# A change to a kernel

A Trainium2 kernel in raw Bass. Each change is traced through the code before it is run; then its result is given, and at the end why.

## The inputs

From the reference program:

~~~python
D_MODEL = 2048
BATCH = 1
SEQ = 256
DEPTH = 2
GRID_W = 64
CTX_LEN = 256
D_MLSTM = D_MODEL // 2
N_MLSTM_HEADS = 4
MLSTM_HEAD_DIM = D_MLSTM // N_MLSTM_HEADS
MLSTM_CHUNK = 64
QK_CONV = 3
N_DIR = 2
D_POOL = D_MODEL - D_MLSTM
POOL_WINDOWS = (2, 4, 8, 16)
N_POOL_GROUPS = len(POOL_WINDOWS)
POOL_GROUP_DIM = D_POOL // N_POOL_GROUPS
N_GATE = 2 * N_DIR * N_MLSTM_HEADS
N_IN_EVEN = 5 * D_MLSTM + N_GATE + 2 * D_POOL
EVEN_SPLITS = (D_MLSTM, 2 * D_MLSTM, 3 * D_MLSTM, 4 * D_MLSTM, 5 * D_MLSTM,
               5 * D_MLSTM + N_GATE, 5 * D_MLSTM + N_GATE + D_POOL)
D_SGU = D_MODEL
N_SGU_HEADS = 8
SGU_HEAD_DIM = D_SGU // N_SGU_HEADS
SGU_CHUNK = 128
N_IN_ODD = 3 * D_SGU
N_EVEN = (DEPTH + 1) // 2
N_ODD = DEPTH // 2
DEEPNORM_ALPHA = (2.0 * DEPTH) ** 0.25
DEEPNORM_BETA = (8.0 * DEPTH) ** -0.25
LN_EPS = 1e-5
DEPTH_2 = 1
PLE_DIM = 256
RMS_EPS = 1e-6
N_HEADS = 16
QK_NOPE_DIM = 128
QK_ROPE_DIM = 64
V_HEAD_DIM = 128
QK_HEAD_DIM = QK_NOPE_DIM + QK_ROPE_DIM
def setup_inputs(seed=0):
    out = dict(first_inputs(seed))
    for name, value in second_inputs(seed + 1).items():
        if name != "x":
            out[name + "_2"] = value
    return out
def setup_inputs(seed=0):
    import zlib
    import numpy as np
    out = dict(_drawn_inputs(seed))
    spreads = {}
    factors = {'ctx': 2.855,
     'conv_qk': 2.719,
     'b_igate': 64.0,
     'mh_norm_g': 5.963,
     'pool_scale': 4.221,
     'sgu_ln_g': 4.774,
     'sgu_ln_b': 7.933,
     'b_sp': 3.501,
     'b_gate_2': 8.0,
     'q_norm_2': 4.816,
     'kv_norm_2': 3.941,
     'b_rg_a_2': 64.0,
     'b_rg_x_2': 64.0,
     'ple_norm_2': 26.025,
     'conv_b_2': 5.63,
     'ffn_norm_2': 2.923}
    for name, (base, spread) in spreads.items():
        noise = np.random.default_rng([zlib.crc32(name.encode()), seed]).standard_normal(out[name].shape)
        drawn = base * np.exp(spread * noise) if base else spread * noise
        out[name] = __import__('jax').numpy.asarray(drawn.astype(out[name].dtype))
    for name, factor in factors.items():
        out[name] = (out[name] * factor).astype(out[name].dtype)
    return out
~~~

## The kernel

This version passes the check below. Parts that the changes do not touch are left out, as marked.

~~~python
from contextlib import ExitStack
import numpy as np
import concourse.bass as bass
from concourse import mybir
F32 = mybir.dt.float32
F32R = mybir.dt.float32r
U32 = mybir.dt.uint32
F16 = mybir.dt.float16
ALU = mybir.AluOpType
ACT = mybir.ActivationFunctionType
AX = mybir.AxisListType.X
P = 128
T = 256
# ... lines 14 to 20 left out
NH = 4
ALPHA = 4.0 ** 0.25
LN_EPS = 1e-5
RMS_EPS = 1e-6
ROW = 64
PAD = 8
ROWP = ROW + 2 * PAD
# ... lines 28 to 32 left out
GR = 4
NG = KC // GR
# ... lines 35 to 104 left out
    for name, pattern, iters, tiles, eng in STAGES:
        s = Stage()
        s.name, s.pattern, s.iters, s.tiles, s.eng = name, pattern, iters, tiles, eng
# ... lines 108 to 130 left out
def program(nc, A, out):
    with ExitStack() as ctx:
# ... lines 133 to 147 left out
        cond = fixed("cond", [P, KC, 2], F32)
        mrow = fixed("mrow", [64, T], F32)
        erow = fixed("erow", [64, T], F32)
        acol = fixed("acol", [P, 2, 4, 4], F32)
# ... lines 152 to 156 left out
        def zone(name, kb, shape, dt=F32):
            off = z0 + int(kb * KB)
            assert off + int(np.prod(shape[1:])) * 4 <= nc.sbuf_usable_end, (name, off)
            return place(name, shape, dt, off)
        bank = [ctx.enter_context(nc.psum_tensor(f"bank{i}", [P, 512], F32)) for i in range(8)]
        sems = {}
        def S(name):
            if name not in sems:
                sems[name] = ctx.enter_context(nc.semaphore(name))
            return sems[name]
# ... lines 167 to 175 left out
        ident, ones = C("ident"), C("ones")
        def bc(ap, n):
            return ap.unsqueeze(1).to_broadcast([ap.shape[0], n, ap.shape[1]])
        def flat(ap):
            return ap.rearrange("p a b -> p (a b)")
        xl = [zone("xl_hi", 0, [P, KC, T], F32R), zone("xl_lo", 16, [P, KC, T], F32R)]
        xc = [zone("xc_hi", 32, [P, KC, T], F32R), zone("xc_lo", 48, [P, KC, T], F32R)]
# ... lines 183 to 190 stand in the diff
        gt = zone("gate_t", 102, [64, 512])
        gw = zone("gate_w", 104, [64, 512])
        gp = zone("gate_p", 106, [64, 512])
        gq = zone("gate_q", 108, [64, 512])
        sigo = zone("sig_o", 32, [P, 8, T])
# ... lines 196 to 208 stand in the diff
        hsq = zone("h_square", 117.25, [P, T])
        arow = zone("ada_rows", 114, [4, 2, 512])
        ch = zone("cond_parts", 110, [P, KC, 4], F32R)
# ... lines 212 to 285 left out
        def _(sp):
            sp.dma_start(cond[:], A["cond"]).then_inc(S("cond_in"), 16)
# ... lines 288 to 319 left out
            sp.wait_ge(S("out_done"), 16 * NG)
# ... lines 321 to 333 left out
        def _(pool):
# ... lines 335 to 343 left out
            for s in ORDER[1:]:
                if s.npi:
                    def body(it, last):
                        for j in range(s.npi):
# ... lines 348 to 351 left out
                            for f in range(2):
                                b = (2 * (s.n0 + j) + f) % NBUF
                                pool.wait_ge(hi_done, 2 * n + f + 1)
                                pool.tensor_tensor(lb[b][:], ring[slot][:, f * HALF:(f + 1) * HALF],
                                                   hb[b][:].bitcast(F32), ALU.subtract).then_inc(lo_done, 1)
# ... lines 357 to 364 left out
        def _(pe):
            def moving_ready(name, g):
# ... lines 367 to 370 left out
                else:
                    pe.wait_ge(S(done + "_dve"), uses * (NG - n) + g - n + 1)
            def n_unit(s, movs, per_tile, it, j):
                n_tiles = s.tiles // len(movs)
                n = s.n0 + j + it * s.npi
                for f in range(2):
                    b = (2 * (s.n0 + j) + f) % NBUF
                    pe.wait_ge(lo_done, 2 * n + f + 1)
                    for i in range(8 * f, min(8 * f + 8, n_tiles * per_tile)):
# ... lines 380 to 383 left out
                        if k == 0:
                            pe.wait_ge(tile_free[s.eng], s.base + tile[-1] + 1 + it * (s.npi * s.tiles))
# ... lines 386 to 421 left out
            def feature_sum(src, dst, ready, value, done):
                n = src.shape[1]
                for k in range(n):
                    if k % GR == 0 and (k == 0 or n == KC):
                        pe.wait_ge(S(ready), value + k // GR)
                    mm = pe.matmul(dst, ones, src[:, k, :], start=(k == 0), stop=(k == n - 1))
                mm.then_inc(S(done), 1)
            def acc_sum(dst, value, done):
                pe.wait_ge(S("h_acc"), value)
                pe.matmul(dst, ones, hacc[:], start=True, stop=True).then_inc(S(done), 1)
# ... lines 432 to 446 left out
            def ada_turn(g):
                pe.wait_ge(S("ada_rows"), 2 * g + 2)
                if g:
                    pe.wait_ge(S("mod_ready"), g)
                for b in range(2):
                    for c in range(GR):
                        mm = pe.matmul(bank[6][:, 4 * (b * GR + c):4 * (b * GR + c) + 4],
                                       arow[:, b, c * P:(c + 1) * P], ident[0:4, 0:4],
                                       start=True, stop=True, skip_group_check=True)
                mm.then_inc(S("ada_cols"), 1)
            def both_sets(dst, w, b, i, mvs, k, first, last):
                for w_, x in ((w[0], 0), (w[0], 1), (w[1], 0)):
                    for m, mv in enumerate(mvs):
                        mm = pe.matmul(dst[:, m * T:(m + 1) * T], w_[b][:, (i % 8) * P:(i % 8 + 1) * P], mv[x][:, k, :],
                                       start=(first and w_ is w[0] and x == 0 and m == 0), stop=(last and w_ is w[1]),
                                       skip_group_check=True)
# ... lines 463 to 465 left out
            for n, (kind, g, i) in enumerate(FIRST):
                for gt_ in range(NG):
# ... lines 468 to 488 left out
            def v_transposes(i):
# ... lines 490 to 493 left out
                pe.wait_ge(S("v_tok"), i + 1)
                for t in range(4):
                    mm = pe.transpose(bank[6][:, t * P:(t + 1) * P],
                                      vst[:, i % 4, 1 - t // 2, (t % 2) * P:(t % 2 + 1) * P], ident)
                mm.then_inc(S("vt_done"), 1)
            v_transposes(0)
# ... lines 500 to 520 stand in the diff
            pe.wait_ge(tile_free["D"], TILES + PLAN["poolw"].td)
            for g in range(4):
                for j in range(2):
                    for k in range(2):
                        i = (g * 2 + k) * 2 + j
                        mv = upad[:, 2 * g + k, :].rearrange("p (r c) -> p r c", r=4)[:, :, PAD:PAD + ROW]
# ... lines 527 to 541 stand in the diff
                for t in range(4):
                    for c in range(2):
                        mm = pe.matmul(bank[5 + t // 2][:, (t % 2) * T:(t % 2 + 1) * T],
                                       kk[:, 2 * hd + c, t * P:(t + 1) * P], qq[:, 2 * hd + c, :],
                                       start=(c == 0), stop=(c == 1), skip_group_check=True)
                mm.then_inc(S("scores_done"), 1)
            def prob_value(i):
# ... lines 549 to 587 stand in the diff
            run("v1", [xl])
            acc_sum(bank[5][:, 0:T], 2, "lnv_sum")
            feature_sum(sq1, bank[6][:, 0:T], "lnv_in", 1, "lnv_sum")
            run("u1", [xl], mid=(1, lambda: ada_sum(4)))
            pe.wait_ge(S("v1_norm"), NG)
            for g in range(8):
                if g >= 2:
                    pe.wait_ge(S("v1_tok"), g - 1)
                for i in range(4):
                    j = 4 * g + i
                    mm = pe.transpose(bank[5 + g % 2][:, i * P:(i + 1) * P], vf[:, j % 16, (j // 16) * P:(j // 16 + 1) * P],
                                      ident)
# ... lines 600 to 606 stand in the diff
                    pe.wait_ge(S("sgu_read"), c - 3)
                for t in range(2):
                    mm = pe.matmul(b[:, t * P:(t + 1) * P], vt1[:, t, c * P:(c + 1) * P],
                                   w[:, (c // 2) * P:(c // 2 + 1) * P], start=True, stop=True, skip_group_check=True)
# ... lines 611 to 632 left out
            for g in range(8):
                if g >= 2:
                    pe.wait_ge(S("v2_tok"), g - 1)
                for i in range(4):
                    j = 4 * g + i
                    mm = pe.transpose(bank[5 + g % 2][:, i * P:(i + 1) * P], v2f[:, j % 16, (j // 16) * P:(j // 16 + 1) * P], ident)
# ... lines 639 to 667 left out
            def att_values(hd):
# ... lines 669 to 673 left out
                pe.matmul(bank[5 + hd % 2][:, P:T], vt2[:, 1, hd * P:(hd + 1) * P], ptt[hd % 2][:, T:T + P],
                          start=False, stop=True, skip_group_check=True).then_inc(S("att_o"), 1)
# ... lines 676 to 688 left out
            for c in range(KC):
# ... lines 690 to 692 left out
                ma = pe.matmul(b[:, 0:T], wa[:, c * P:(c + 1) * P], xcv[:, c, :], start=True, stop=True,
                               skip_group_check=True)
                mx_ = pe.matmul(b[:, T:2 * T], wx[:, c * P:(c + 1) * P], xcv[:, c, :], start=True, stop=True,
                                skip_group_check=True)
# ... lines 697 to 771 left out
        def _(act):
            def hi(n, place):
                slot, loads, n_static = place
                act.wait_ge(slot_loaded[slot], 16 * loads)
                for f in range(2):
                    b = (2 * n_static + f) % NBUF
                    act.wait_ge(half_done, 2 * n + f + 1)
                    act.activation(hb[b][:], ring[slot][:, f * HALF:(f + 1) * HALF], ACT.Copy).then_inc(hi_done, 1)
# ... lines 780 to 792 left out
            def by_group(dst, src, func, ready, before, done):
                for g in range(NG):
                    act.wait_ge(S(ready), before + g + 1)
                    act.activation(flat(dst[:, g * GR:(g + 1) * GR, :]), flat(src[:, g * GR:(g + 1) * GR, :]), func
                                   ).then_inc(S(done), 1)
            roots = [0]
            def root(ap):
                roots[0] += 1
                act.preload_act_table(ACT.Sqrt)
                act.wait_ge(S("var_ready"), roots[0])
                act.activation(ap, ap, ACT.Sqrt).then_inc(S("root_done"), 1)
            def run(name, evac=None, first=(), mid=None, table=None):
                s = PLAN[name]
                if table is not None:
                    act.preload_act_table(table)
# ... lines 808 to 820 left out
                return t[:, bass.ds(i, 1), :].rearrange("p a t -> p (a t)")
# ... lines 822 to 828 stand in the diff
                act.activation(arow[:, b, :], bank[4 + b][0:4, :], ACT.Copy).then_inc(S("ada_rows"), 1)
            def x_hi(g):
                for m, (pair, src) in enumerate(((xl, tl_), (xc, tc_))):
                    act.wait_ge(S("xm_tmp"), 2 * g + m + 1)
                    act.activation(flat(pair[0][:, g * GR:(g + 1) * GR, :]), flat(src[:, g * GR:(g + 1) * GR, :]), ACT.Copy
                                   ).then_inc(S("xm_hi"), 1)
            for n in range(NFIRST + 1):
                for g in range(NG):
# ... lines 837 to 851 left out
            run("gates")
# ... lines 853 to 859 stand in the diff
                    act.wait_ge(S("h1_ready"), 1)
                act.activation(flat(h[:]), flat(h[:]), ACT.Copy, scale=ALPHA).then_inc(S(f"ax{i}"), 1)
# ... lines 862 to 878 stand in the diff
                    act.activation(flat(hq[:]), flat(hs[:, 2 * g:2 * g + 2, :]), ACT.Square
                                   ).then_inc(S("hn_sq"), 1)
                if i >= 4 and i % 2 == 0:
                    root(hr[:, (i - 4) // 2, :])
            by_group(xl[0], y0, ACT.Copy, "y0", 0, "y0_hi")
# ... lines 884 to 886 left out
            by_group(xl[0], tx, ACT.Copy, "xm1_tmp", 0, "xm1_hi")
# ... lines 888 to 890 left out
            run("u1", lambda i, ps: act.activation(at_chunk(uu, i), ps, ACT.Copy))
            run("z1", lambda i, ps: act.activation(at_chunk(zz, i), ps, ACT.Silu), table=ACT.Silu)
            by_group(yh[0], uu, ACT.Copy, "y1", 0, "y1_hi")
# ... lines 894 to 896 left out
            def rms(i):
                if i in (1, 3):
                    by_group(rq, h, ACT.Square, "h_ready", (i // 2) * NG, "rms_in")
                root(rstd[:])
                if i < 4:
                    by_group(xl[0], rt, ACT.Copy, "rms_t", (i - 1) * NG, "n2_hi")
            rms(1)
            act.dma_start(con2[:], A["con2"]).then_inc(S("con2_in"), 16)
            def c_square(i, a, b, dst):
                act.wait_ge(S("c_evac"), i)
                act.activation(flat(csq[:, dst:dst + b - a, :]), flat(cr[:, a:b, :]), ACT.Square).then_inc(S("csq"), 1)
            def c_hi(i, a, b, dst):
                act.wait_ge(S("c_norm"), i)
                act.activation(flat(cn[0][:, dst:dst + b - a, :]), flat(cr[:, a:b, :]), ACT.Copy).then_inc(S("cn_hi"), 1)
# ... lines 911 to 918 left out
            def o_hi(hd):
                act.wait_ge(S("att_o"), hd + 1)
                act.activation(oh[0][:, hd, :], bank[5 + hd % 2][:, 0:T], ACT.Copy).then_inc(S("o_hi"), 1)
            for hd in range(HEADS):
                act.wait_ge(S("att_max"), hd + 1)
                for t, a, n in ((1, 0, T), (0, T, P)):
                    act.activation(sm[hd % 2][:, a:a + n], sm[hd % 2][:, a:a + n], ACT.Exp,
                                   bias=mx[:, 2 * (hd % 4) + t:2 * (hd % 4) + t + 1],
# ... lines 927 to 934 left out
            act.activation(lam_s[:], lam_s[:], ACT.Exp, scale=-1.0).then_inc(S("lam_exp"), 1)
            for c in range(KC):
# ... lines 937 to 941 left out
                act.activation(xr[:, c, :], b[:, 0:T], ACT.Sigmoid, bias=V("b_ra", c)).then_inc(S("rg_r"), 1)
                if c >= 2:
                    act.wait_ge(S("ix_used"), c - 1)
                act.activation(rw[:, c % 2, :], b[:, T:2 * T], ACT.Sigmoid, bias=V("b_rx", c)).then_inc(S("rg_used"), 1)
            def decay():
                act.wait_ge(S("la_ready"), 1)
                act.activation(flat(xr[:]), flat(la[:]), ACT.Exp).then_inc(S("a_ready"), 1)
            def tanh():
                act.wait_ge(S("a_ready"), 1)
                act.activation(flat(la[:]), flat(la[:]), ACT.Tanh).then_inc(S("a_ready"), 1)
            def mult_root():
                act.wait_ge(S("m2_ready"), 1)
                act.activation(flat(la[:]), flat(la[:]), ACT.Sqrt).then_inc(S("mult_ready"), 1)
# ... lines 955 to 971 left out
            def gate_exp():
                act.wait_ge(S("topk_done"), 1)
                act.activation(flat(bv[:].rearrange("p t h k -> p t (h k)")),
                               flat(bv[:].rearrange("p t h k -> p t (h k)")), ACT.Exp).then_inc(S("gate_e"), 1)
# ... lines 976 to 1001 left out
            act.activation(flat(pt_r[:, 0, :, :]), flat(pt_x[:]), ACT.Copy).then_inc(S("p_hi"), 1)
# ... lines 1003 to 1006 left out
        def _(dve):
            seq_sem = S("dve_seq")
            seq = [0, 0]
            def go(ins):
                seq[0] += 1
                return ins.then_inc(seq_sem, 1)
            def sync():
                dve.wait_ge(seq_sem, seq[1] + seq[0])
# ... lines 1015 to 1081 left out
            def lo(pair, src, hi_name, value, done):
                dve.wait_ge(S(hi_name), value)
                dve.tensor_tensor(pair[1], src, pair[0].bitcast(F32), ALU.subtract).then_inc(S(done), 1)
# ... lines 1085 to 1100 left out
            def inv_sqrt(dst, total, n, eps):
                go(dve.tensor_scalar(dst, total, 1.0 / n, eps, ALU.mult, ALU.add))
                event("var_ready")
                dve.wait_ge(S("root_done"), events["var_ready"])
                go(dve.reciprocal(dst, dst)); sync()
            def group(t, g):
                return t[:, g * GR:(g + 1) * GR, :]
            def layer_norm(x, total, sum_sem, centred, each, name, scaled=None):
                dve.wait_ge(S(sum_sem), 1)
                for g in range(NG):
                    dve.scalar_tensor_tensor(group(x, g), bc(total[0][:, 0:T], GR), -1.0 / D, group(x, g),
                                             ALU.mult, ALU.add).then_inc(S(centred), 1)
                dve.wait_ge(S(centred), NG)
                dve.wait_ge(S(sum_sem), 2)
                inv_sqrt(rstd[:], total[1][:, 0:T], D, LN_EPS)
                for g in range(NG):
                    go(dve.tensor_tensor(group(x, g), group(x, g), bc(rstd[:], GR), ALU.mult)); sync()
                    for c in range(g * GR, (g + 1) * GR):
                        each(c)
                    event(name)
# ... lines 1121 to 1130 left out
            def acc_done(s):
                dve.wait_ge(tile_free["D"], TILES + s.td + s.npi * s.iters * s.tiles)
                event("h_acc")
            def event(name):
                sync()
                dve.memset(tick[:], 0.0).then_inc(S(name), 1)
                dve.wait_ge(S(name), events.setdefault(name, 0) + 1)
                events[name] += 1
            events = {}
            for i, (sem_, n) in enumerate(((half_done, NBUF), (tile_free["D"], TILES), (tile_free["A"], TILES),
# ... lines 1141 to 1147 stand in the diff
                if g == 0:
                    dve.wait_ge(S("vec_in"), 16)
                for b, first, one in ((0, 16, 1.0), (1, 0, 0.0)):
                    cols = bank[6][:, 16 * b:16 * b + 16].rearrange("p (c s) -> p c s", s=4)
                    part = mod[:, first + GR * g:first + GR * (g + 1), :]
                    bias = V("ada_b", first + GR * g, GR).unsqueeze(2).to_broadcast([P, GR, 2])
                    go(dve.scalar_tensor_tensor(part, cols[:, :, 0:2], one, bias, ALU.add, ALU.add)); sync()
                    go(dve.tensor_tensor(part, cols[:, :, 2:4], part, ALU.add))
                event("mod_ready")
                for x, s, tmp, name in ((h, 0, tl_, "x_in"), (tc_, 1, tc_, "ctx_in")):
# ... lines 1158 to 1161 left out
                    event("xm_tmp")
            def x_lo(g):
                for m, (pair, src) in enumerate(((xl, tl_), (xc, tc_))):
                    lo([group(pair[0], g), group(pair[1], g)], group(src, g), "xm_hi", 2 * g + m + 1, "xm_lead")
            for n in range(NFIRST + 1):
                for g in range(NG):
# ... lines 1168 to 1171 left out
                for f in range(2 if n < NFIRST else 0):
                    b = (2 * n + f) % NBUF
                    dve.wait_ge(hi_done, 2 * n + f + 1)
                    dve.tensor_tensor(lb[b][:], ring[n % RING][:, f * HALF:(f + 1) * HALF], hb[b][:].bitcast(F32),
                                      ALU.subtract).then_inc(lo_done, 1)
            dve.wait_ge(half_done, NBUF + 2 * NFIRST)
            dve.wait_ge(S("xm_lead"), 2 * NG)
# ... lines 1179 to 1192 left out
            go(dve.scalar_tensor_tensor(gt[:], gf[:], -1.0, gf[:], ALU.mult, ALU.max))
            event("gate_abs")
# ... lines 1195 to 1201 stand in the diff
                    ada(sv, j, 0)
                dve.wait_ge(half_done, NBUF + 2 * (sv.n0 + j) + 2)
# ... lines 1204 to 1214 left out
            go(dve.tensor_tensor(gf[:], gf[:], gq[:], ALU.subtract))
            go(dve.memset(gp[:], 0.0)); sync()
            def scan(dst, src, other, op, init):
                go(dve.tensor_tensor_scan(dst[0:4, :], src[0:4, :], other[0:4, :], init, op, op))
                go(dve.tensor_tensor_scan(dst[32:36, T - 1::-1], src[32:36, T - 1::-1], other[32:36, T - 1::-1],
                                          init, op, op)); sync()
                go(dve.tensor_tensor_scan(dst[32:36, 2 * T - 1:T - 1:-1], src[32:36, 2 * T - 1:T - 1:-1],
# ... lines 1222 to 1235 stand in the diff
                go(dve.tensor_scalar(at(dst, i, a, a + T), ps, vcol(name, 8 + i), None, ALU.mult)); sync()
                go(dve.scalar_tensor_tensor(at(dst, i, a + 1, a + T), ps[:, 0:T - 1], vcol(name, i),
# ... lines 1238 to 1245 stand in the diff
                    ada(s, j, it)
                    dve.wait_ge(half_done, NBUF + 2 * (s.n0 + j + it * s.npi) + 2)
                    for m in range(2):
                        conv3("conv_k", kk, it * s.npi + j, bank[(s.t0 + 2 * j + m) % TILES][:, 0:T], T - m * T
                              ).then_inc(tile_free["D"], 1)
                    if j < 3:
# ... lines 1252 to 1257 stand in the diff
            ada_only("zm")
            dve.wait_ge(half_done, NBUF + 2 * PLAN["q"].n0)
# ... lines 1260 to 1264 left out
            dve.wait_ge(S("ada_sum"), 3)
# ... lines 1266 to 1271 stand in the diff
                go(dve.tensor_tensor(pa[:, :, 1:80], u[:, :, 0:79], u[:, :, 1:80], ALU.add)); sync()
# ... lines 1273 to 1277 left out
                go(dve.tensor_tensor(oth[:, :, 0:ROW], res[:, :, PAD:PAD + ROW],
                                     bc(C("invcnt", g * ROW, (g + 1) * ROW), 8), ALU.mult)); sync()
                go(dve.tensor_tensor(u[:, :, PAD:PAD + ROW], oth[:, :, 0:ROW], u[:, :, PAD:PAD + ROW], ALU.subtract))
                sync()
            event("pooled")
# ... lines 1283 to 1287 left out
            event("yp_done")
# ... lines 1289 to 1321 stand in the diff
                for b in range(2):
                    go(dve.scalar_tensor_tensor(a[:, 2 * b:2 * b + 2, :],
                                                bank[5 + b][:].rearrange("p (t q) -> p t q", t=2), 1.0 / 16,
# ... lines 1325 to 1341 stand in the diff
                x = hs[:, 2 * g:2 * g + 2, :]
                dve.wait_ge(S("root_done"), value)
                go(dve.reciprocal(hr[:, g, :], hr[:, g, :])); sync()
                go(dve.tensor_tensor(x, x, bc(hr[:, g, :], 2), ALU.mult)); sync()
                for c in (2 * g, 2 * g + 1):
                    go(dve.scalar_tensor_tensor(silm[:, c, :], hs[:, c, :], V("mh_g", c), silm[:, c, :],
                                                ALU.mult, ALU.mult))
                if g % 2:
# ... lines 1350 to 1362 stand in the diff
                    head_gate((i - 2) // 2)
                if i >= 4 and i % 2 == 0:
                    head_out((i - 4) // 2, value)
            for g in range(2):
                event("y0")
# ... lines 1368 to 1390 left out
            event("h1_ready")
# ... lines 1392 to 1401 left out
            for g in range(8):
                dve.wait_ge(S("v1_tp"), g + 1)
                dve.tensor_copy(vt1[:, g // 4, (g % 4) * 512:(g % 4 + 1) * 512], bank[5 + g % 2][:]
# ... lines 1405 to 1411 stand in the diff
                b_sp = slot_sp[:, HALF + (c // 2) * P:HALF + (c // 2 + 1) * P]
                dve.wait_ge(S("sgu_done"), c + 1)
                dve.tensor_tensor(vst1[:, c % 2, :].rearrange("p (n t) -> p n t", n=2),
                                  bank[4 + c % 4][:, 0:T].rearrange("p (n t) -> p n t", n=2), bc(b_sp, 2), ALU.add
# ... lines 1416 to 1424 left out
            for g in range(NG):
# ... lines 1426 to 1429 left out
                event("y1")
# ... lines 1431 to 1438 left out
            def normed(i, g, dst, name):
                dve.wait_ge(S("rms_sum"), i)
                inv_sqrt(rstd[:], bank[0 if i == 3 else 7][:, 0:T], D, RMS_EPS)
                def body(c):
                    go(dve.scalar_tensor_tensor(at(dst, c), at(h, c), vcol(g, c), rstd[:], ALU.mult, ALU.mult))
# ... lines 1444 to 1448 left out
            def c_ready(n):
                dve.wait_ge(tile_free["D"], TILES + PLAN["cc"].td + n)
                event("c_evac")
            def c_norm(i, bk, a, n, name):
# ... lines 1453 to 1457 left out
                event("c_norm")
# ... lines 1459 to 1540 left out
            def conv4(i, ps, _):
                x = at(xcv, i)
                go(dve.tensor_scalar(x, ps, vcol("conv_w", 48 + i), vcol("conv_b", i), ALU.mult, ALU.add)); sync()
                for j in (2, 1, 0):
                    ins = dve.scalar_tensor_tensor(at(xcv, i, 3 - j, T), ps[:, 0:T - 3 + j], vcol("conv_w", 16 * j + i),
# ... lines 1546 to 1628 left out
            for t in range(2):
# ... lines 1630 to 1636 left out
                dst = gg[:, t, 2, :, :]
# ... lines 1638 to 1675 left out
            for r in range(2):
                def hot_2(i, k, r=r):
                    dve.tensor_tensor(oe[k][:], places[:, r * I2:(r + 1) * I2, :],
                                      bc(picked[:, 1, bass.ds(i * TG, TG)], I2), ALU.is_equal).then_inc(S("hot_2"), 1)
# ... lines 1680 to 1769 left out
def layout(a):
# ... lines 1771 to 1854 left out
    cond = np.ascontiguousarray(np.stack([columns(a["c"][0]), columns(a["c_ctx"])], 2))
# ... lines 1856 to 1869 left out
~~~

## The check

Each version is built for the chip and then run in the instruction-level simulator with its race detector on. The run must end, and the outputs must be finite and agree with the reference within bounds. A version can fail by a data race, a semaphore race, a deadlock, NaN or inf, wrong values, a read of memory that it has not written, or a refusal by the build. The simulator fills memory that was never written with NaN and refuses most reads of bytes that still belong to an earlier tile.

## Change 1, to the kernel above

~~~diff
--- before.py
+++ after.py
@@ -183,8 +183,8 @@
         tc_ = zone("tmp_ctx", 66, [P, KC, T])
         tl_ = zone("tmp_lat", 82, [P, KC, T])
         kk = zone("k0", 66, [P, 8, 512])
-        vv = zone("v0", 82, [P, 4, 1024])
-        qq = zone("q0", 98, [P, 8, T])
+        vv = zone("v0", 82, [P, 4, NH, 257])
+        qq = zone("q0", 98.0625, [P, 8, T])
         vst = zone("vstage", 66, [P, 4, 2, T])
         gi = zone("gate_i", 98, [64, 512])
         gf = zone("gate_f", 100, [64, 512])
@@ -196,13 +196,13 @@
         y0 = zone("y0", 40, [P, KC, T])
         silm, silp = y0[:, 0:8, :], y0[:, 8:16, :]
         upad = zone("u_pad", 56, [P, 8, 4 * ROWP])
-        ps_ = [zone("pool_a", 106, [P, 8, ROWP]), zone("pool_b", 108.5, [P, 8, ROWP])]
+        ps_ = [zone("pool_a", 106.0625, [P, 8, ROWP]), zone("pool_b", 108.5625, [P, 8, ROWP])]
         pt = [zone("probs0", 0, [P, 4, T]), zone("probs1", 4, [P, 4, T])]
         hs = zone("h_sum", 8, [P, 8, T])
-        ebc = [zone("ebc0", 16, [P, T]), zone("ebc1", 17, [P, T])]
-        dn = zone("dn", 18, [P, T])
-        dn2 = zone("dn2", 19, [P, T])
-        ht = zone("h_tmp", 20, [P, 2, T])
+        mb = zone("m_rows", 16, [P, 2 * NH, T])
+        hk = [zone("h_tok0", 24, [P, 2, T]), zone("h_tok1", 26, [P, 2, T])]
+        ecol = zone("e_cols", 112, [P, 2, 2, NH])
+        dcol = zone("den_cols", 112.0625, [P, 2, 2])
         hq = zone("h_sq", 106, [P, 2, T])
         hr = zone("h_rstd", 108, [P, 4, T])
         hacc = zone("h_acc", 116.25, [P, T])
@@ -500,21 +500,35 @@
             pe.wait_ge(S("v_lead"), 8)
             run("v", [xl, xc], extra=lambda it, j: v_transposes(j + 1))
             ada_sum(0)
-            pe.wait_ge(S("a_rows"), 1)
+            pe.wait_ge(S("gate_rows"), 1)
             for d in range(2):
                 for t in range(4):
                     mm = pe.matmul(bank[5][:, (d * 4 + t) * 4:(d * 4 + t) * 4 + 4],
                                    gi[:, t * P:(t + 1) * P], ident[0:64, 32 * d:32 * d + 4],
                                    start=True, stop=True, skip_group_check=True)
-            mm.then_inc(S("a_cols"), 1)
+            mm.then_inc(S("gate_cols"), 1)
             run("k", [xl, xc], extra=lambda it, j: v_transposes(j + 5) if j < 3 else None)
             ada_sum(1)
+            pe.wait_ge(S("rows_ready"), 1)
+            for d in range(2):
+                for t in range(2):
+                    at_ = 32 + (d * 2 + t) * 4
+                    mm = pe.matmul(bank[5][:, at_:at_ + 4], erow[:, t * P:(t + 1) * P],
+                                   ident[0:64, 32 * d:32 * d + 4], start=True, stop=True, skip_group_check=True)
+            mm.then_inc(S("gate_cols"), 1)
             run("q", [xl])
             run("o", [xl])
             run("zm", [xl])
             run("up", [xl])
             ada_sum(2)
             run("zp", [xl])
+            pe.wait_ge(S("mod_ready"), NG + 1)
+            for i in range(2 * NH):
+                pick = ident[0:64, 32 * (i % 2) + i // 2:32 * (i % 2) + i // 2 + 1].to_broadcast([64, P])
+                mm = pe.matmul(bank[4 + i // 2][:, (i % 2) * T:(i % 2 + 1) * T], pick, mrow[:], start=True, stop=True,
+                               skip_group_check=True)
+                if i % 2:
+                    mm.then_inc(S("bc_done"), 1)
             w = slot_wait("poolw")
             pe.wait_ge(S("pooled"), 1)
             pe.wait_ge(tile_free["A"], TILES + PLAN["poolw"].ta)
@@ -527,15 +541,6 @@
                         mm = pe.matmul(bank[g][:, j * T:(j + 1) * T], w[:, i * P:(i + 1) * P], mv,
                                        start=(k == 0), stop=(k == 1), skip_group_check=True)
             mm.then_inc(plain_done, 1)
-            def gates_bc(i):
-                hd, d = i // 2, i % 2
-                if i >= 1:
-                    pe.wait_ge(S("bc_used"), i)
-                for r, row in enumerate((mrow, erow)):
-                    pick = ident[0:64, 32 * d + hd:32 * d + hd + 1].to_broadcast([64, P])
-                    mm = pe.matmul(bank[7][:, r * T:(r + 1) * T], pick, row[:], start=True, stop=True,
-                                   skip_group_check=True)
-                mm.then_inc(S("bc_done"), 1)
             def scores(hd):
                 if hd >= 1:
                     pe.wait_ge(S("probs_ready"), 2 * hd)
@@ -549,39 +554,47 @@
                 hd, d = i // 2, i % 2
                 pe.wait_ge(S("probs_ready"), i + 1)
                 if i >= 2:
-                    pe.wait_ge(S("num_used"), i - 1)
-                order = [(0, 0, T), (1, 0, T), (2, 0, T), (3, P, T)] if d == 0 else \
-                        [(0, 0, T), (1, 0, T), (3, 0, T), (2, 0, P)]
-                num, den = bank[2 * (i % 2)], bank[2 * (i % 2) + 1]
-                for c in range(3):
-                    for n, (t, a, b) in enumerate(order):
-                        dst = den[:, a:b] if c == 2 else num[:, c * T + a:c * T + b]
-                        lhs = ones if c == 2 else vv[:, t, hd * 256 + c * P:hd * 256 + (c + 1) * P]
-                        mm = pe.matmul(dst, lhs, pt[i % 2][:, t, a:b], start=(n == 0), stop=(n == 3),
-                                       skip_group_check=True)
+                    pe.wait_ge(S("h_half") if d == 0 else S("h_tok"), hd)
+                for c in range(2):
+                    tiles = ([0, 1, 2], [0, 1, 2, 3])[c] if d == 0 else ([0, 1, 3, 2], [0, 1, 3])[c]
+                    for n, t in enumerate(tiles):
+                        mm = pe.matmul(bank[2 * (i % 2) + c][:, 0:257], pt[i % 2][:, t, c * P:(c + 1) * P], vv[:, t, hd, :],
+                                       start=(n == 0), stop=(n == len(tiles) - 1), skip_group_check=True)
                 mm.then_inc(S("num_done"), 1)
-            pe.wait_ge(S("rows_ready"), 1)
-            pe.wait_ge(S("k_silu"), 1)
-            pe.wait_ge(S("q_silu"), 1)
-            pe.wait_ge(S("v_tok"), 8 + 1)
-            pe.wait_ge(S("yp_done"), 1)
-            gates_bc(0)
-            scores(0)
+            def turn_head(g):
+                pe.wait_ge(S("h_tok"), g + 1)
+                if g:
+                    pe.wait_ge(S("hn_in"), g)
+                for c in range(2):
+                    for t in range(2):
+                        mm = pe.transpose(bank[4][:, c * T + t * P:c * T + (t + 1) * P], hk[g % 2][:, t, c * P:(c + 1) * P],
+                                          ident)
+                mm.then_inc(S("h_turned"), 1)
             def head_sum(g, r):
                 pe.wait_ge(S("hn_in") if r == 0 else S("hn_sq"), g + 1)
+                if r == 0 and g:
+                    pe.wait_ge(S("var_ready"), g)
                 for c in range(2):
-                    mm = pe.matmul(bank[4][:, r * T:(r + 1) * T], ones, hs[:, 2 * g + c, :] if r == 0 else hq[:, c, :],
+                    mm = pe.matmul(bank[7][:, r * T:(r + 1) * T], ones, hs[:, 2 * g + c, :] if r == 0 else hq[:, c, :],
                                    start=(c == 0), stop=(c == 1), skip_group_check=True)
                 mm.then_inc(S("hn_sum"), 1)
-            for i in range(2 * NH + 2):
-                if i + 1 < 2 * NH:
-                    gates_bc(i + 1)
+            pe.wait_ge(S("qk_silu"), 2)
+            pe.wait_ge(S("v_tok"), 8 + 1)
+            pe.wait_ge(S("scan_in"), 2)
+            pe.wait_ge(S("bc_kept"), NH)
+            scores(0)
+            pe.wait_ge(S("yp_done"), 1)
+            for i in range(2 * NH + 3):
                 if i % 2 == 1 and i // 2 + 1 < NH:
                     scores(i // 2 + 1)
                 if i < 2 * NH:
                     prob_value(i)
-                if i >= 2:
-                    head_sum((i - 2) // 2, i % 2)
+                if i >= 2 and i % 2 == 0 and (i - 2) // 2 < NH:
+                    turn_head((i - 2) // 2)
+                if i >= 3 and i % 2:
+                    head_sum((i - 3) // 2, 0)
+                if i >= 4 and i % 2 == 0:
+                    head_sum((i - 4) // 2, 1)
             run("out0", [xl], extra=lambda it, j: ada_sum(3) if j == 14 else None)
             acc_sum(bank[5][:, 0:T], 1, "ln0_sum")
             feature_sum(sq0, bank[6][:, 0:T], "ln0_in", 1, "ln0_sum")
@@ -600,7 +613,7 @@
                 mm.then_inc(S("v1_tp"), 1)
             w = slot_wait("wsp")
             pe.wait_ge(S("v1_tok"), 8)
-            pe.wait_ge(S("mod_g1"), 1)
+            pe.wait_ge(S("mod_ready"), NG + 2)
             for c in range(KC):
                 b = bank[4 + c % 4]
                 if c >= 4:
@@ -822,7 +835,7 @@
             act.wait_ge(S("cond_in"), 16)
             act.activation(flat(cond[:]), flat(cond[:]), ACT.Silu).then_inc(S("cond_ready"), 1)
             act.wait_ge(S("cond_ready"), 1)
-            act.activation(ch[:, :, 0:2], cond[:], ACT.Copy).then_inc(S("cond_hi"), 1)
+            act.activation(ch[:, :, 0:2], cond[:], ACT.Copy).then_inc(S("cond_ready"), 1)
             act.wait_ge(S("init"), 1)
             s0 = PLAN["first"]
             def ada_row(b):
@@ -853,7 +866,7 @@
             act.wait_ge(S("gate_abs"), 1)
             act.activation(gw[:], gt[:], ACT.Exp, scale=-1.0).then_inc(S("gate_exp"), 1)
             run("v")
-            act.wait_ge(S("m_rows"), 1)
+            act.wait_ge(S("gate_rows"), 2)
             act.activation(erow[:], erow[:], ACT.Exp, scale=-1.0).then_inc(S("rows_ready"), 1)
             def alpha_x(i):
                 if i:
@@ -862,17 +875,40 @@
             run("k", first=(lambda: alpha_x(0),))
             run("q")
             act.wait_ge(tile_free["D"], TILES + PLAN["q"].td)
-            act.activation(flat(kk[:]), flat(kk[:]), ACT.Silu).then_inc(S("k_silu"), 1)
+            act.activation(flat(kk[:]), flat(kk[:]), ACT.Silu).then_inc(S("qk_silu"), 1)
             act.wait_ge(tile_free["D"], TILES + PLAN["o"].td)
-            act.activation(flat(qq[:]), flat(qq[:]), ACT.Silu).then_inc(S("q_silu"), 1)
+            act.activation(flat(qq[:]), flat(qq[:]), ACT.Silu).then_inc(S("qk_silu"), 1)
             run("o", lambda i, ps: act.activation(at_chunk(sigo, i), ps, ACT.Sigmoid), table=ACT.Sigmoid)
             run("zm", lambda i, ps: act.activation(at_chunk(silm, i), ps, ACT.Silu), table=ACT.Silu)
             run("up")
             run("zp", lambda i, ps: act.activation(at_chunk(silp, i), ps, ACT.Silu), table=ACT.Silu)
+            act.preload_act_table(ACT.Exp)
+            for b in range(NH):
+                act.wait_ge(S("bc_done"), b + 1)
+                act.activation(flat(mb[:, 2 * b:2 * b + 2, :]), bank[4 + b][:], ACT.Copy).then_inc(S("bc_kept"), 1)
+            act.wait_ge(S("bc_kept"), NH)
+            act.wait_ge(S("scan_in"), 1)
+            def weights(i):
+                hd, d = i // 2, i % 2
+                if i >= 2:
+                    act.wait_ge(S("num_done"), i - 1)
+                for t in range(4):
+                    ins = act.activation(pt[i % 2][:, t, :], mb[:, i, :], ACT.Exp, scale=-1.0,
+                                         bias=acol[:, d, t, hd:hd + 1])
+                ins.then_inc(S("gexp"), 1)
+            def forward_h(hd):
+                act.wait_ge(S("den_f"), hd + 1)
+                if hd >= 2:
+                    act.wait_ge(S("h_turned"), hd - 1)
+                for c in range(2):
+                    ins = act.activation(hk[hd % 2][:, c, :], bank[c][:, 0:T], ACT.Copy, scale=dcol[:, 0, c:c + 1])
+                ins.then_inc(S("h_half"), 1)
+            weights(0)
             for i in range(2 * NH + 3):
-                if i < 2 * NH:
-                    act.wait_ge(S("args"), i + 1)
-                    act.activation(flat(pt[i % 2][:]), flat(pt[i % 2][:]), ACT.Exp, scale=-1.0).then_inc(S("gexp"), 1)
+                if i + 1 < 2 * NH:
+                    weights(i + 1)
+                if i >= 1 and i % 2 and (i - 1) // 2 < NH:
+                    forward_h((i - 1) // 2)
                 if i >= 3 and i % 2:
                     g = (i - 3) // 2
                     act.wait_ge(S("hc"), g + 1)
@@ -1141,7 +1177,7 @@
                                            (S("v_tok"), 1), (S("g_done"), 2), (S("g_used"), 2),
                                            (S("init"), 1))):
                 dve.memset(rstd[:, i:i + 1], 0.0).then_inc(sem_, n)
-            dve.wait_ge(S("cond_hi"), 1)
+            dve.wait_ge(S("cond_ready"), 2)
             dve.tensor_tensor(ch[:, :, 2:4], cond[:], ch[:, :, 0:2].bitcast(F32), ALU.subtract).then_inc(S("cond_lo"), 1)
             def modulated(g):
                 dve.wait_ge(S("ada_cols"), g + 1)
@@ -1195,7 +1231,7 @@
             s = sv = PLAN["v"]
             def v_out(i):
                 dve.wait_ge(S("vt_done"), i + 1)
-                dve.tensor_copy(vv[:, :, i * P:(i + 1) * P], bank[6][:].rearrange("p (t f) -> p t f", t=4)
+                dve.tensor_copy(vv[:, :, i // 2, (i % 2) * P:(i % 2 + 1) * P], bank[6][:].rearrange("p (t f) -> p t f", t=4)
                                 ).then_inc(S("v_tok"), 1)
             def v_step(j):
                 if j >= 1:
@@ -1222,14 +1258,14 @@
                                           other[32:36, 2 * T - 1:T - 1:-1], dst[32:36, 0:1], op, op)); sync()
             scan(gt, gf, gp, ALU.add, 0.0)
             go(dve.tensor_tensor(gi[:], gi[:], gt[:], ALU.subtract))
-            event("a_rows")
+            event("gate_rows")
             v_step(1)
             scan(gw, gi, gi, ALU.max, 0.0)
             go(dve.tensor_copy(mrow[:], gw[:, T:2 * T]))
             go(dve.tensor_tensor(erow[:], gw[:, T:2 * T], gt[:, T:2 * T], ALU.add))
             sync()
             go(dve.tensor_scalar(erow[:], erow[:], -88.0, None, ALU.max))
-            event("m_rows")
+            event("gate_rows")
             for j in range(2, 4):
                 v_step(j)
             def conv3(name, dst, i, ps, a):
@@ -1238,8 +1274,9 @@
                                             at(dst, i, a + 1, a + T), ALU.mult, ALU.add)); sync()
                 return dve.scalar_tensor_tensor(at(dst, i, a, a + T - 1), ps[:, 1:T], vcol(name, 16 + i),
                                                 at(dst, i, a, a + T - 1), ALU.mult, ALU.add)
-            dve.wait_ge(S("a_cols"), 1)
-            go(dve.tensor_copy(acol[:].rearrange("p d t h -> p (d t h)"), bank[5][:, 0:32])); sync()
+            dve.wait_ge(S("gate_cols"), 1)
+            go(dve.tensor_copy(acol[:].rearrange("p d t h -> p (d t h)"), bank[5][:, 0:32]))
+            event("scan_in")
             s = PLAN["k"]
             def k_body(it):
                 for j in range(s.npi):
@@ -1252,6 +1289,8 @@
                         v_out(j + 5)
             ada_start(1)
             loop(s.iters, 4 * s.npi, k_body)
+            go(dve.memset(vv[:, :, :, T:T + 1], 1.0))
+            event("scan_in")
             ada_start(2)
             run("q", lambda i, ps, _: conv3("conv_q", qq, i, ps, 0), per=2 * 4)
             ada_only("o")
@@ -1266,6 +1305,9 @@
             go(dve.tensor_tensor(mod[:, 32:48, 0], bank[4][:, 96:112], V("ada_b", 32, KC), ALU.add))
             go(dve.tensor_tensor(mod[:, 48:64, 0], bank[4][:, 80:96], V("ada_b", 48, KC), ALU.add))
             go(dve.scalar_tensor_tensor(mod[:, 64:80, 0], bank[4][:, 64:80], 1.0, V("ada_b", 64, KC), ALU.add, ALU.add))
+            dve.wait_ge(S("gate_cols"), 2)
+            go(dve.tensor_copy(ecol[:].rearrange("p d t h -> p (d t h)"), bank[5][:, 32:48]))
+            event("mod_ready")
             pa, pb_ = ps_[0], ps_[1]
             for g in range(4):
                 u = upad[:, 2 * g:2 * g + 2, :].rearrange("p c (r w) -> p (c r) w", r=4)
@@ -1289,33 +1331,32 @@
             tri = {0: C("tri_u"), 1: C("tri_l")}
             def h_math(i):
                 hd, d = i // 2, i % 2
-                num, den = bank[2 * (i % 2)], bank[2 * (i % 2) + 1]
+                nums = bank[2 * (i % 2)], bank[2 * (i % 2) + 1]
                 dve.wait_ge(S("num_done"), i + 1)
-                go(dve.scalar_tensor_tensor(dn[:], den[:, 0:T], -1.0, ebc[i % 2][:], ALU.mult, ALU.max)); sync()
-                go(dve.tensor_tensor(dn2[:], den[:, 0:T], dn[:], ALU.max)); sync()
-                go(dve.reciprocal(dn[:], dn2[:])); sync()
-                dst = hs[:, 2 * hd:2 * hd + 2, :] if d == 0 else ht[:]
-                dve.tensor_tensor(dst, num[:].rearrange("p (c t) -> p c t", c=2), bc(dn[:], 2), ALU.mult
-                                  ).then_inc(S("num_used"), 1)
-                dve.wait_ge(S("num_used"), i + 1)
-                if d == 1:
-                    go(dve.tensor_tensor(hs[:, 2 * hd:2 * hd + 2, :], hs[:, 2 * hd:2 * hd + 2, :], ht[:], ALU.add))
-                    sync()
-            def probs_args(i):
-                hd, d = i // 2, i % 2
-                dve.wait_ge(S("bc_done"), i + 1)
-                for t in range(4):
-                    go(dve.tensor_scalar(pt[i % 2][:, t, :], bank[7][:, 0:T], acol[:, d, t, hd:hd + 1], 0.0,
-                                         ALU.subtract, ALU.max))
-                dve.tensor_copy(ebc[i % 2][:], bank[7][:, T:2 * T]).then_inc(S("bc_used"), 1)
-                dve.wait_ge(S("bc_used"), i + 1)
-                event("args")
+                for c in range(2):
+                    go(dve.scalar_tensor_tensor(dcol[:, d, c:c + 1], nums[c][:, T:T + 1], -1.0,
+                                                ecol[:, d, c, hd:hd + 1], ALU.mult, ALU.max))
+                sync()
+                for c in range(2):
+                    go(dve.tensor_tensor(dcol[:, d, c:c + 1], nums[c][:, T:T + 1], dcol[:, d, c:c + 1], ALU.max))
+                sync()
+                go(dve.reciprocal(dcol[:, d, :], dcol[:, d, :]))
+                if d == 0:
+                    event("den_f")
+                    return
+                sync()
+                dve.wait_ge(S("h_half"), hd + 1)
+                for c in range(2):
+                    go(dve.scalar_tensor_tensor(hk[hd % 2][:, c, :], nums[c][:, 0:T], dcol[:, d, c:c + 1],
+                                                hk[hd % 2][:, c, :], ALU.mult, ALU.add))
+                event("h_tok")
             def probs(i):
                 hd, d = i // 2, i % 2
                 dve.wait_ge(S("gexp"), i + 1)
                 a = pt[i % 2]
                 for t, q in ((2, 0), (3, 1)):
-                    go(dve.tensor_tensor(a[:, t, q * P:(q + 1) * P], a[:, t, q * P:(q + 1) * P], tri[d], ALU.mult))
+                    go(dve.scalar_tensor_tensor(a[:, t, q * P:(q + 1) * P], a[:, t, q * P:(q + 1) * P], 1.0, tri[d],
+                                                ALU.min, ALU.mult))
                 sync()
                 if d == 0:
                     dve.wait_ge(S("scores_done"), hd + 1)
@@ -1325,17 +1366,18 @@
                                                 a[:, 2 * b:2 * b + 2, :], ALU.mult, ALU.mult))
                 event("probs_ready")
             def head_gate(g):
-                x = hs[:, 2 * g:2 * g + 2, :]
-                go(dve.tensor_tensor(x, x, sigo[:, 2 * g:2 * g + 2, :], ALU.mult))
+                dve.wait_ge(S("h_turned"), g + 1)
+                go(dve.tensor_tensor(hs[:, 2 * g:2 * g + 2, :], bank[4][:].rearrange("p (c t) -> p c t", c=2),
+                                     sigo[:, 2 * g:2 * g + 2, :], ALU.mult))
                 event("hn_in")
             def head_centre(g):
                 x = hs[:, 2 * g:2 * g + 2, :]
                 dve.wait_ge(S("hn_sum"), 2 * g + 1)
-                go(dve.scalar_tensor_tensor(x, bc(bank[4][:, 0:T], 2), -1.0 / 256, x, ALU.mult, ALU.add))
+                go(dve.scalar_tensor_tensor(x, bc(bank[7][:, 0:T], 2), -1.0 / 256, x, ALU.mult, ALU.add))
                 event("hc")
             def head_var(g):
                 dve.wait_ge(S("hn_sum"), 2 * g + 2)
-                go(dve.tensor_scalar(hr[:, g, :], bank[4][:, T:2 * T], 1.0 / 256, LN_EPS, ALU.mult, ALU.add))
+                go(dve.tensor_scalar(hr[:, g, :], bank[7][:, T:2 * T], 1.0 / 256, LN_EPS, ALU.mult, ALU.add))
                 event("var_ready")
                 return events["var_ready"]
             def head_out(g, value):
@@ -1350,13 +1392,11 @@
                     event("y0")
             for i in range(2 * NH + 3):
                 if i < 2 * NH:
-                    probs_args(i)
-                if i >= 4 and i % 2 == 0:
-                    value = head_var((i - 4) // 2)
-                if i < 2 * NH:
                     probs(i)
                 if 1 <= i <= 2 * NH:
                     h_math(i - 1)
+                if i >= 4 and i % 2 == 0:
+                    value = head_var((i - 4) // 2)
                 if i >= 3 and i % 2:
                     head_centre((i - 3) // 2)
                 if 2 <= i <= 2 * NH and i % 2 == 0:
@@ -1405,7 +1445,7 @@
                                 ).then_inc(S("v1_tok"), 1)
             dve.wait_ge(S("ada_sum"), 5)
             go(dve.tensor_tensor(mod[:, 80:96, 0], bank[4][:, 128:144], V("ada_b", 80, KC), ALU.add))
-            event("mod_g1")
+            event("mod_ready")
             slot_sp = ring[PLAN["wsp"].u0 % RING]
             dve.wait_ge(tile_free["A"], TILES + PLAN["z1"].ta)
             for c in range(KC):
~~~

### Trace

1. Hunks in order.
- Placements: `vv` becomes `[P, 4, NH, 257]` at 82, `qq` moves to 98.0625, `ps_` move by 0.0625. `ebc`, `dn`, `dn2`, `ht` give way to `mb` at 16, `hk` at 24 and 26, `ecol` at 112, `dcol` at 112.0625.
- PE: `gate_rows`, `gate_cols` renamed; a second group of `erow` columns goes to bank 5 columns 32 to 47. Broadcasts of `mrow` fill banks 4 to 7 once. `gates_bc` goes.
- PE: `prob_value` makes tokens the output partitions, 257 columns per bank; `turn_head` uses bank 4, `head_sum` bank 7; loop order changes.
- PE: `mod_g1` becomes `mod_ready` at NG + 2.
- ACT: `cond_ready` counts to 2, `qk_silu` replaces two names, `weights`, `forward_h` and copies into `mb` are added.
- DVE: `cond_ready` 2, `v_out` index, `gate_rows`, `scan_in`, ones column, `ecol`, new `h_math`, `probs`, `head_gate`, bank 7, loop order, `mod_ready`.

2. Byte map of the zone, offsets from z0. `vv` has 4*4*257*4 = 16448 bytes, so it runs from 83968 to 100416, which is 98.0625 KiB. `qq` starts there and takes 8*256*4 = 8192 bytes, ending at 108608, which is 106.0625 KiB. `ps_` take 2560 bytes each: 106.0625 to 108.5625 to 111.0625. `mb` takes 8192 bytes, 16 to 24; `hk` 24 to 28; `ecol` 64 bytes, 112 to 112.0625; `hr` 108 to 112. The context line is unmoved: `hq = zone("h_sq", 106, [P, 2, T])`, 2048 bytes from 108544 to 110592.

3. Does `hq` share bytes with a live `qq`? The common bytes are 108544 to 108607, 64 bytes, 16 floats. In `qq` they begin 8128 bytes in, element 2032 = 7*256 + 240: chunk 7, queries 240 to 255. In `hq` they are chunk 0, columns 0 to 15. Chunk 7 is read by `qq[:, 2 * hd + c, :]` with hd = 3, c = 1. Who reads and writes when has to be traced.

4. PE trips: `if i % 2 == 1 and i // 2 + 1 < NH: scores(i // 2 + 1)` gives scores(1) at i = 1, scores(2) at i = 3, scores(3) at i = 5. ACT trips: at i = 3, g = 0, it waits `hc` 1 and writes all of `flat(hq[:])` with Square. At PE i = 4, `head_sum(0, 1)` waits `S("hn_sq")` 1, which that Square increments. PE then goes on to i = 5 and scores(3). So the g = 0 Square always lands before scores(3) reads chunk 7. Nothing writes `qq` again after the conv and the Silu that gives `qk_silu` 2.

5. Is it then a race rather than a steady overwrite? The Silu on `qq` precedes PE's wait on `qk_silu` 2, and `hc` follows PE's scores and sums, so Silu and Square are ordered. The g = 1 Square comes after `hc` 2, which needs `hn_sum` 3, made by `head_sum(1, 0)` at the end of PE i = 5, after scores(3); the Trainium skill's TensorE page says matmuls complete in program order. Thus the reads of scores(3) lie between two ordered writes. There is no unordered pair: every schedule gives the same substituted numbers. Those bytes are written, finite squares of centred h, in place of the query values, so head 3's scores for queries 240 to 255 use wrong data in one of its two feature chunks.

6. Does this reach an output? `probs` multiplies the weights by these scores for hd = 3, d = 0 and d = 1, `prob_value(6)` and `prob_value(7)` use them, and the quotient goes through `hk`, bank 4, `hs`, `head_gate` to `y0` and `out0`. The quotient's numerator and denominator both change, and the head norm rescales the result without restoring its direction. Half of a dot product being replaced for 16 of 256 tokens is far from rounding.

7. Other overlaps. `vv`'s last 64 bytes lie on `gi` columns 0 to 15. Only `v_out(7)` writes there (t = 3, hd = 3, second half), and the ones column. Those come in the k phase, after DVE waits `gate_cols` 1, which follows PE's reads of `gi`, and after the scans on DVE itself. `mb` and `pt` lie on `xl`; ACT writes them after `bc_done`, which PE issues after `run("zp", [xl])`. These are closed.

8. Bank 5: does PE's second `gate_cols` group collide with the DVE copy of columns 0 to 31? It follows `run("k", ...)`, whose v transposes wait on v_tok as far as the printed lines show, and whose 16 tiles of evacuation follow that copy on DVE. The broadcasts to banks 4 to 7 wait `mod_ready` NG + 1 = 5, an event placed after the `ecol` copy and the bank 4 reads. Closed. `modulated` supplies the first four of those counts, and NG + 2 follows on the same engine.

9. Semaphore totals: `cond_ready` 1 then 2, both from ACT in order; `qk_silu` 2 needs both; `scan_in` 1 is `acol`, 2 the ones; ACT needs 1, PE 2. `gate_rows` 1 and 2 are DVE events. No count can be met by the wrong increment.

10. Head loop for deadlock. ACT: `weights(0)`, then `weights(1)` at i = 0; at i = 1 `weights(2)` waits `num_done` 1, and `forward_h(0)` waits `den_f` 1, from DVE `h_math(0)` at i = 1. DVE i = 2: `probs(2)`, `h_math(1)` waits `h_half` 1, `head_gate(0)` waits `h_turned` 1. PE i = 2 does `prob_value(2)` on `probs_ready` 3 and `h_half` 1, then `turn_head(0)`. At i = 4 PE's `turn_head(1)` needs `h_tok` 2, from `h_math(3)`, which DVE now does before `head_var(0)`. The tail at i = 10 only sums on PE and roots on ACT. It moves on. Bank reuse closes by `h_half`/`h_tok`, `hn_in` for bank 4 and `var_ready` for bank 7.

11. Legality and range: 257 fp32 columns fit one bank; ACT and DVE read PSUM with one PSUM tensor each. `weights` drops the clamp before Exp, so a masked key could exceed 1; `ALU.min` with 1.0 bounds the diagonal blocks before the mask. An overflow to inf needs an exponent above 88, for which the printed lines give no sign. The blocks that are masked whole are not in `tiles`.

12. Weighing: the one certain fault is the 64 bytes of `qq` under `hq`, ordered and finite, hence a wrong result instead of a race or NaN. The remaining doubt is whether 16 tokens of one head exceed the bounds. The forecast is wrong values.

Verdict before the run: it gives wrong values (chance of passing: 8 in 100).

### Result

The version read memory that it had not written, or went out of bounds.

~~~text
RuntimeError: Attempt to read data for sbuf tensor q0_80 (id: 37) accessed memory that's potentially conflicting with
  - h_sq_101 (line 136, 
~~~

## Trying a fix

Step 3 found it: `q0_80` (id 37) is `qq`, and `h_sq_101`, named before the message is cut, is `hq`. The moved `qq` set it off. A repair needs 2048 bytes outside `qq`; at 106.0625 `hq` would meet `hr`, while 28 follows `hk`.

~~~diff
--- before.py
+++ after.py
@@ -204,5 +204,5 @@
         ecol = zone("e_cols", 112, [P, 2, 2, NH])
         dcol = zone("den_cols", 112.0625, [P, 2, 2])
-        hq = zone("h_sq", 106, [P, 2, T])
+        hq = zone("h_sq", 28, [P, 2, T])
         hr = zone("h_rstd", 108, [P, 4, T])
         hacc = zone("h_acc", 116.25, [P, T])
~~~

`hq` now takes 28 to 30 KiB, clear of `qq`, `hk` and `sig_o`. Those bytes belong to `xl_lo`, whose last reads precede `bc_done`; it is rewritten only after `y0`, when the head sums are over. The risk is a tile in the left-out lines placed at 28, or a second fault in the head loop that the refused read hid. Both seem smaller than the chance of a pass. Chance of passing: 85 in 100.

The patched version passed the check.

The run confirms that moving `hq` to 28 lifts the refusal and that the loop behind it passes; the patched version was not run on a chip. The patch cures the fault, adds no wait and gives up no part of the change. `run("out0", [xl]` reads `xl_lo` again, so "last reads" holds only for the values it held before the head loop. That it is "rewritten only after `y0`" rests partly on left-out lines. Another repair, not run, would put `hq` at 106.0625 and move `hr`, `ecol` and `dcol` each up by 0.0625.

## Why change 1 failed

The rule that decides the case comes from the check's text and the message: most reads through one tensor's name are refused where another tensor has written the bytes since the reading tensor's last write of them, whatever order the semaphores give. Before the change `qq` stood at 98 and ended at 106, exactly where `hq` begins. By the code's addresses and order, a chip would take squares for query values in head 3: finite wrong scores (not run).

The trace in hindsight. Steps 2 to 5 reached the shared bytes and the order of the accesses with correct numbers. The forecast drawn from them in step 12 is false: "ordered and finite, hence a wrong result instead of a race or NaN". It weighed a race, NaN and wrong values but left out the check's printed sentence, that the simulator "refuses most reads of bytes that still belong to an earlier tile". `scores(3)` is such a read, so the run stops there, before any output is compared.

To carry over. When a hand-placed buffer grows or moves, recompute the end of each neighbour and look for unmoved buffers placed at the old end. If one buffer's write falls between the other buffer's last write of the shared bytes and a read of them under that other name, this checker refuses most such reads even where semaphores order the two.
